# A change to a kernel

A Trainium2 kernel in raw Bass. Each change is traced through the code before it is run; then its result is given, and at the end why.

## The inputs

From the reference program:

~~~python
D_MODEL = 1024
BATCH = 1
SEQ = 256
DEPTH = 2
CHUNK = 64
Q_BLOCK = 128
N_A_LAYERS = DEPTH // 2
N_B_LAYERS = DEPTH - N_A_LAYERS
DIFF_HEADS = 8
DIFF_HEAD_DIM = D_MODEL // (2 * DIFF_HEADS)
DIFF_V_DIM = 2 * DIFF_HEAD_DIM
SB_HEADS = 16
SB_HEAD_DIM = D_MODEL // SB_HEADS
PEER_HEADS = 8
PEER_N_KEYS = 128
PEER_N_EXPERTS = PEER_N_KEYS * PEER_N_KEYS
PEER_TOPK = 16
PEER_QUERY_DIM = 128
PEER_HALF = PEER_QUERY_DIM // 2
PEER_TOKEN_BLOCK = 128
ROPE_THETA = 10000.0
LN_EPS = 1e-5
RMS_EPS = 1e-5
DEEPNORM_ALPHA = (2.0 * DEPTH) ** 0.25
DEEPNORM_BETA = (8.0 * DEPTH) ** -0.25
DEPTH_2 = 4
N_MIXERS = 3
D_FF = 4 * D_MODEL
RMS_EPS_2 = 1e-6
N_BUCKETS = 32
MAX_DISTANCE = 128
N_BIAS_HEADS = 16
A_HEADS = 16
A_HEAD_DIM = 64
IDX_HEADS = 8
IDX_DIM = 64
TOPK_MAX = 256
A_IN = A_HEADS * A_HEAD_DIM + 2 * A_HEAD_DIM + IDX_HEADS * IDX_DIM + IDX_DIM + IDX_HEADS
B_HEADS = 16
B_KV_HEADS = 4
B_HEAD_DIM = 64
WINDOW = 128
B_IN = (B_HEADS + 2 * B_KV_HEADS) * B_HEAD_DIM
def setup_inputs(seed=0):
    out = dict(first_inputs(seed))
    for name, value in second_inputs(seed + 1).items():
        if name != "x":
            out[name + "_2"] = value
    return out
def setup_inputs(seed=0):
    import zlib
    import numpy as np
    out = dict(_drawn_inputs(seed))
    spreads = {}
    factors = {'a_q_gain_2': 8.0,
     'a_k_gain_2': 8.0,
     'b_q_gain_2': 8.0,
     'b_k_gain_2': 8.0,
     'c_q_a_gain_2': 8.0,
     'c_kv_a_gain_2': 8.0,
     'c_q_gain_2': 8.0,
     'c_k_gain_2': 8.0}
    for name, (base, spread) in spreads.items():
        noise = np.random.default_rng([zlib.crc32(name.encode()), seed]).standard_normal(out[name].shape)
        drawn = base * np.exp(spread * noise) if base else spread * noise
        out[name] = __import__('jax').numpy.asarray(drawn.astype(out[name].dtype))
    for name, factor in factors.items():
        out[name] = (out[name] * factor).astype(out[name].dtype)
    return out
~~~

## The kernel

This version passes the check below. Parts that the changes do not touch are left out, as marked.

~~~python
import math
from contextlib import ExitStack
import numpy as np
import concourse.bass as bass
from concourse import mybir
F32 = mybir.dt.float32
U32 = mybir.dt.uint32
I32 = mybir.dt.int32
ALU = mybir.AluOpType
ACT = mybir.ActivationFunctionType
AX = mybir.AxisListType
P = 128
T = 256
NT = T // P
D = 1024
KB = D // P
BANK = 512
SLOTS = 4
SLOT_COLS = 512
FF = 4 * D
FB = FF // P
HD = 64
HEADS = 16
DIFF_V = 128
PEER_HEADS, PEER_KEYS, TOPK, SEL = 8, 128, 16, 128
IDX_HEADS, K_SEL = 8, 64
KV_HEADS = 4
Q_RANK, KV_RANK, NOPE, ROPE, QK = 256, 128, 64, 32, 96
WINDOW = 128
N_BUCKETS, MAX_DISTANCE = 32, 128
A_IN = HEADS * HD + 2 * HD + IDX_HEADS * HD + HD + IDX_HEADS
B_IN = (HEADS + 2 * KV_HEADS) * HD
C_IN = Q_RANK + KV_RANK + ROPE
ALPHA = 4.0 ** 0.25
LAMBDA_INIT = 0.8 - 0.6 * math.exp(-0.3 * 0)
LN_EPS = 1e-5
RMS_EPS = 1e-5
RMS_EPS_2 = 1e-6
GAIN_ROWS = 2 * 4 * KB + Q_RANK // P + KV_RANK // P
MASKED = -1e30
TAKEN = -3e38
# ... lines 42 to 44 left out
ROUNDER = 1.5 * 2 ** 23
PI_BELOW = 3.1415925
CONSTS_LOADED = 16 * 11
GATHER_SLOTS = 8
GATHER_HALF = GATHER_SLOTS // 2
INDEX_SETS = 4
GATHERS_A_PASS = INDEX_SETS * GATHER_HALF
CONST_COLS = {}
_at = 0
for _name, _width in (("identity", P), ("flip", P), ("chunk_mask", NT * T), ("causal_mask", NT * T),
                      ("window_mask", T), ("stick_mask", 384), ("later", P), ("ones", P),
# ... lines 56 to 59 left out
CONST_WIDTH = _at
SMALL_COLS = {}
# ... lines 62 to 66 left out
SMALL_WIDTH = _at
def constants():
    c = np.zeros((P, CONST_WIDTH), np.float32)
    def put(name, value):
        at, width = CONST_COLS[name]
        c[:value.shape[0], at:at + width] = value.reshape(value.shape[0], width)
# ... lines 73 to 103 left out
    def __init__(self, sem):
        self.sem, self.total = sem, 0
    def plan(self, n=1):
        before = self.total
        self.total += n
        return before
class Group:
    def __init__(self, bank, filled, freed):
        self.bank, self.filled, self.freed, self.free = bank, filled, freed, freed - 1
class Chunk:
    pass
def build(nc, A, out):
    es = ExitStack()
    with es:
        def sb(name, shape, dt=F32):
            return es.enter_context(nc.sbuf_tensor(name, shape, dt))
        def sem(name):
            return es.enter_context(nc.semaphore(name))
# ... lines 122 to 125 left out
        heads_arena = sb("heads_arena", [P, FB * T])
# ... lines 127 to 130 left out
        gathered = arena[:, :].rearrange("p (s d) -> p s d", d=D)
# ... lines 132 to 138 left out
        scratch = sb("scratch", [P, 12 * T])
# ... lines 140 to 149 left out
        rstd = sb("rstd", [P, 64])
        sums = sb("sums", [P, 64])
# ... lines 152 to 161 left out
        scores = y[:, :, 0:2048]
        cand = y[:, 0, 2048:3072], y[:, 1, 2048:3072]
        peer_k = heads_arena[:, HEADS * T:2 * HEADS * T]
        match = peer_k[:, 0:2048]
        p_at = [2048]
        def peer_tile(width, dt=F32):
            a = peer_k[:, p_at[0]:p_at[0] + width]
            p_at[0] += width
            return a if dt == F32 else a.bitcast(dt)
        top_v = peer_tile(256)
        top_i = peer_tile(256, U32)
        top_if = peer_tile(256)
        best_v = peer_tile(SEL)
        best_i = peer_tile(SEL, U32)
        part_i = peer_tile(SEL, U32)
        part_f = peer_tile(SEL)
        first_id = peer_tile(SEL)
        second_id = peer_tile(SEL)
        unused = scratch[:, 0:D]
        dots = scratch[:, D:D + SEL]
        gelu = scratch[:, D + SEL:D + 2 * SEL]
        gates = scratch[:, D + 2 * SEL:D + 4 * SEL].rearrange("p (t e) -> p t e", t=NT)
        expert = scratch[:, D + 4 * SEL:D + 6 * SEL].bitcast(U32).rearrange("p (t e) -> p t e", t=NT)
        expert_now = sb("expert_now", [P, INDEX_SETS, GATHER_HALF], U32)
        psum = [es.enter_context(nc.psum_tensor(f"psum{b}", [P, BANK], F32)) for b in range(8)]
        rel_bias = sb("rel_bias", [P, HEADS])
        bias_mirrored = heads_arena[:, 0:HEADS * T].rearrange("p (h k) -> p h k", h=HEADS)
# ... lines 189 to 191 left out
        bias_rows = nc.dram_tensor("bias_rows", (HEADS, 384), F32, kind="Internal").ap()
        def const_at(name):
            at, width = CONST_COLS[name]
            return const[:, at:at + width]
        def small_at(name):
            at, width = SMALL_COLS[name]
            return small[:, at:at + width]
        identity = const_at("identity")
# ... lines 200 to 204 left out
        def over(ap, n):
            return ap.unsqueeze(1).broadcast_to([ap.shape[0], n, ap.shape[1]])
        def each(ap, n):
            return ap.unsqueeze(2).broadcast_to([ap.shape[0], ap.shape[1], n])
        psum_filled = [sem(f"psum_filled{b}") for b in range(8)]
        psum_freed = [sem(f"psum_freed{b}") for b in range(8)]
        weight_loaded = [sem(f"weight_loaded{s}") for s in range(SLOTS)]
        weight_used = [sem(f"weight_used{s}") for s in range(SLOTS)]
        gather_landed = [sem(f"gather_landed{s}") for s in range(GATHER_SLOTS)]
# ... lines 214 to 221 left out
        dve_step = sem("dve_step")
# ... lines 223 to 243 left out
        gate_asked = Counter(sem("gate_asked"))
        gate_given = Counter(sem("gate_given"))
        routed = Counter(sem("routed"))
        dots_ready = Counter(sem("dots_ready"))
        gelu_ready = Counter(sem("gelu_ready"))
        expert_copied = Counter(sem("expert_copied"))
        slot_free = Counter(sem("slot_free"))
        hidden_step = sem("hidden_step")
        fills, frees = [0] * 8, [0] * 8
        slot_uses, slot_release = [0] * SLOTS, [None] * SLOTS
        uses_signalled = [0] * SLOTS
        turn = [0]
        def group(bank, times=1, fill=True):
            g = Group(bank, fills[bank] + 1, frees[bank] + 1)
            fills[bank] += times if fill else 0
            frees[bank] += times
            return g
# ... lines 261 to 270 left out
        def column_chunks(matrix, n):
            v = matrix.rearrange("(k p) n -> p k n", p=P)
            return [(v[:, :, at:min(at + SLOT_COLS, n)], KB, min(SLOT_COLS, n - at)) for at in range(0, n, SLOT_COLS)]
# ... lines 274 to 303 left out
            def __init__(self, parts):
                self.groups = [(srcs, dst, group(n % 8)) for n, (srcs, dst) in enumerate(parts)]
                self.last = self.groups[-1][2]
        def turn_to(src, dst, blocks=KB, width=P):
            parts = []
            for t in range(NT):
                for b in range(0, blocks, 4):
                    n = min(4, blocks - b)
                    parts.append(([src[:, t, (b + j) * width:(b + j + 1) * width] for j in range(n)],
                                  dst[0:width, b:b + n, t * P:(t + 1) * P]))
            return parts
# ... lines 315 to 324 left out
            def __init__(self):
                n = HEADS
                self.log0, self.sp0, self.w0 = stick_log_ready.plan(n), stick_sp_ready.plan(n), stick_w_ready.plan(n)
                self.e0, self.a0, self.done0 = stick_e_ready.plan(n), stick_a_ready.plan(n), unit_done.plan(n)
                self.s = [group(u % 2) for u in range(n)]
                self.t = [group(2 + u % 2) for u in range(n)]
                self.v = [[group(4 + 2 * h + t, fill=False) for t in range(NT)] for h in range(2)]
        class Index:
            def __init__(self):
                self.used0 = relu_used.plan(NT * IDX_HEADS)
                self.s = [group(u % 4) for u in range(NT * IDX_HEADS)]
# ... lines 336 to 363 left out
        class Peer:
            def __init__(self, layer):
# ... lines 366 to 368 left out
                                      for b in range(0, PEER_HEADS, 4)])
                self.q = ProjectionT(column_chunks(A["peer_w_q"][layer], D))
                self.s = [[group(4 * t + b) for b in range(4)] for t in range(NT)]
                self.gate0, self.routed0 = gate_asked.plan(NT), routed.plan(NT)
                gate_given.plan(NT)
                self.dots0 = dots_ready.plan(NT)
                gelu_ready.plan(NT)
                self.copied0 = expert_copied.plan(NT * 2 * (SEL // GATHER_HALF))
                self.gather0 = slot_free.plan(NT * 2 * SEL)
        slot_free.plan(0)
        k96 = y[:, :, HEADS * QK:2 * HEADS * QK]
        x_loaded_turn = Turn(turn_to(x, xT))
        diff_in = Projection(column_chunks(A["w_qkv_a"][0], 3 * D))
# ... lines 382 to 463 left out
            def half(h):
                return slice(HD * (h % 2), HD * (h % 2) + HD)
# ... lines 466 to 479 left out
        KINDS = ("selected", "window", "latent")
        def unit(u):
            return u % HEADS, u // HEADS, (u // HEADS + 1) * P
# ... lines 483 to 485 left out
            def load_small(name, src):
                at, width = SMALL_COLS[name]
                sp.dma_start(small[:, at:at + width], src.partition_broadcast(P)).then_inc(consts_loaded, 16)
            def load_weights(p):
                for c in p.chunks:
                    if c.after:
                        sp.wait_ge(*c.after)
                    sp.dma_start(c.view, c.src).then_inc(weight_loaded[c.slot], 16)
            def load_ln(k):
                if k:
                    sp.wait_ge(x_ready.sem, ln_x[k])
                sp.dma_start(ln_gb[:, 0, :], A["ln_g"][k // 2, k % 2].partition_broadcast(P)).then_inc(ln_loaded, 16)
                sp.dma_start(ln_gb[:, 1, :], A["ln_b"][k // 2, k % 2].partition_broadcast(P)).then_inc(ln_loaded, 16)
            def load_keys(layer):
                for c in range(2):
                    sp.dma_start(sub_keys[:, :, c * HD:(c + 1) * HD],
                                 A["peer_sub_keys"][layer, :, c].rearrange("h k d -> k h d")).then_inc(keys_loaded, 16)
# ... lines 503 to 553 left out
        def _(pe):
            def bank_free(g):
                if g.free > 0:
                    pe.wait_ge(psum_freed[g.bank], g.free)
            def copied(g):
                pe.wait_ge(psum_freed[g.bank], g.freed)
# ... lines 560 to 616 left out
            def stick_attend(s):
                q, k, v = heads_of("stick")
                later, ones = const_at("later"), const_at("ones")
                for i in range(HEADS + 2):
                    if i < HEADS:
                        g = s.s[i]
                        bank_free(g)
                        half = slice(HD * (i % 2), HD * (i % 2) + HD)
                        pe.matmul(psum[g.bank][:, 0:T], kT[half, i // 2, 0:P], qT[half, i // 2, :], start=True, stop=True)
                        pe.matmul(psum[g.bank][:, T:384], kT[half, i // 2, P:T], qT[half, i // 2, P:T], start=True, stop=True)\
                            .then_inc(psum_filled[g.bank], 1)
                    if 0 <= i - 1 < HEADS:
                        u = i - 1
                        g = s.t[u]
                        pe.wait_ge(stick_sp_ready.sem, s.sp0 + u + 1)
                        bank_free(g)
                        sp_ = stick_sp[:, u % 2, :]
                        pe.matmul(psum[g.bank][:, 0:P], later, sp_[:, 0:P], start=True, stop=True)
                        pe.matmul(psum[g.bank][:, P:T], later, sp_[:, P:T], start=True, stop=False)
                        pe.matmul(psum[g.bank][:, P:T], ones, sp_[:, T:384], start=False, stop=True)
                        pe.matmul(psum[g.bank][:, T:384], later, sp_[:, T:384], start=True, stop=True)\
                            .then_inc(psum_filled[g.bank], 1)
                    if 0 <= i - 2 < HEADS:
                        u = i - 2
                        g0, g1 = s.v[u // 8]
                        pe.wait_ge(stick_a_ready.sem, s.a0 + u + 1)
                        if u % 8 == 0:
                            bank_free(g0)
                            bank_free(g1)
                        a = stick_a[:, u % 2, :]
                        at = slice(u % 8 * HD, u % 8 * HD + HD)
                        pe.matmul(psum[g0.bank][:, at], a[:, 0:P], v(u, 0), start=True, stop=True)
                        pe.matmul(psum[g1.bank][:, at], a[:, P:T], v(u, 0), start=True, stop=False)
                        pe.matmul(psum[g1.bank][:, at], a[:, T:384], v(u, 1), start=False, stop=True)\
                            .then_inc(unit_done.sem, 1)
            def peer(p, x_value):
                pe.wait_ge(x_ready.sem, x_value)
                turns(p.x_turn)
                pe.wait_ge(keys_loaded, 32 * (p.layer + 1))
                turns(p.key_turn)
                copied(p.x_turn.last)
                project_turned(p.q)
                copied(p.q.last)
                copied(p.key_turn.last)
                for t in range(NT):
                    for b in range(4):
                        g = p.s[t][b]
                        bank_free(g)
                        for j in range(4):
                            h, c = b % 2 * 4 + j, b // 2
                            mm = pe.matmul(psum[g.bank][:, j * P:(j + 1) * P], qT[c * HD:(c + 1) * HD, h, t * P:(t + 1) * P],
                                           keysT[c * HD:(c + 1) * HD, h, :], start=True, stop=True)
                        mm.then_inc(psum_filled[g.bank], 1)
            def index_scores(index):
                for i, g in enumerate(index.s):
                    h, t = i % IDX_HEADS, i // IDX_HEADS
                    half = slice(HD * (h % 2), HD * (h % 2) + HD)
                    bank_free(g)
                    pe.matmul(psum[g.bank][:, 0:(t + 1) * P], qT[half, KB + h // 2, t * P:(t + 1) * P],
                              kT[half, 1, 0:(t + 1) * P], start=True, stop=True).then_inc(psum_filled[g.bank], 1)
            def mlp(l):
                pe.wait_ge(in_ready.sem, l.mlp_h_ready + 1)
# ... lines 679 to 769 left out
        def _(act):
            def filled(g):
                act.wait_ge(psum_filled[g.bank], g.filled)
            def turns(turn, scales=None):
                for n, (srcs, dst, g) in enumerate(turn.groups):
                    filled(g)
                    w = srcs[0].shape[0]
                    src = psum[g.bank][0:dst.shape[0], 0:w * len(srcs)].rearrange("p (b t) -> p b t", t=w)
                    act.activation(dst, src, ACT.Copy, scale=scales[n] if scales else 1.0).then_inc(psum_freed[g.bank], 1)
            def outputs(p, to):
                for c in p.chunks:
                    for _, at, w, t, g in c.blocks:
                        filled(g)
                        act.activation(to(t, at, w), psum[g.bank][:, 0:w], ACT.Copy).then_inc(psum_freed[g.bank], 1)
            def root(k, n):
                act.wait_ge(root_asked.sem, k + 1)
                act.activation(root_out[:, 0:n], root_in[:, 0:n], ACT.Sqrt).then_inc(root_given.sem, 1)
# ... lines 787 to 819 left out
            def peer(p):
                turns(p.x_turn)
                turns(p.key_turn)
                for c in p.q.chunks:
                    for _, b, g in c.blocks:
                        filled(g)
                        act.activation(qT[:, b:b + 2, :], psum[g.bank][:, :].rearrange("p (b t) -> p b t", b=2), ACT.Copy)\
                            .then_inc(psum_freed[g.bank], 1)
                for t in range(NT):
                    for b in range(4):
                        g = p.s[t][b]
                        filled(g)
                        act.activation(scores[:, t, b * BANK:(b + 1) * BANK], psum[g.bank][:, :], ACT.Copy)\
                            .then_inc(psum_freed[g.bank], 1)
                for t in range(NT):
                    act.wait_ge(gate_asked.sem, p.gate0 + t + 1)
                    act.activation(gates[:, t, :], gates[:, t, :], ACT.Exp).then_inc(gate_given.sem, 1)
                    act.wait_ge(dots_ready.sem, p.dots0 + t + 1)
                    act.activation(gelu[:, :], dots[:, :], ACT.Gelu).then_inc(gelu_ready.sem, 1)
            def squares(base):
                for t in range(NT):
                    act.activation(o[:, t, D:2 * D], x[:, t, :], ACT.Square, accum_out=sums[:, t:t + 1])\
                        .then_inc(squares_summed.sem, 1)
# ... lines 843 to 930 left out
        def _(dve):
            steps = [0]
            def then(ins):
                steps[0] += 1
                ins.then_inc(dve_step, 1)
                dve.wait_ge(dve_step, steps[0])
            def filled(g):
                dve.wait_ge(psum_filled[g.bank], g.filled)
            def copied(g):
                dve.wait_ge(psum_freed[g.bank], g.freed)
            def roots(k, n):
                dve.wait_ge(root_given.sem, k + 1)
                then(dve.reciprocal(rstd[:, 0:n], root_out[:, 0:n]))
# ... lines 944 to 953 left out
            def rotate(v, n, width, c, s):
                r = work[:, 0:n * width].rearrange("p (n d) -> p n d", d=width)
                half = width // 2
                dve.tensor_tensor(r[:, :, 0:half], v[:, :, half:width], over(s[:, 0:half], n), ALU.mult)
                then(dve.tensor_tensor(r[:, :, half:width], v[:, :, 0:half], over(s[:, half:width], n), ALU.mult))
                then(dve.tensor_tensor(v, v, over(c, n), ALU.mult))
                then(dve.tensor_tensor(v, v, r, ALU.add))
# ... lines 961 to 1006 left out
            def add_to_x(p, scale):
                for c in p.chunks:
                    for _, at, w, t, g in c.blocks:
                        filled(g)
                        dve.scalar_tensor_tensor(x[:, t, at:at + w], x[:, t, at:at + w], scale, psum[g.bank][:, 0:w],
                                                 ALU.mult, ALU.add).then_inc(psum_freed[g.bank], 1)
                copied(p.last)
# ... lines 1014 to 1027 left out
                        then(last)
                last.then_inc(x_ready.sem, 1)
                dve.wait_ge(x_ready.sem, ln_x[k] + 1)
            def route(p, t):
                copied(p.s[t][3])
                for hc in range(2 * PEER_HEADS):
                    s = scores[:, t, hc * PEER_KEYS:(hc + 1) * PEER_KEYS]
                    for n in range(0, TOPK, 8):
                        v8, i8 = (a[:, hc * TOPK + n:hc * TOPK + n + 8] for a in (top_v, top_i))
                        then(dve.max(v8, s))
                        then(dve.max_index(i8, v8, s))
                        if n == 0:
                            then(dve.match_replace(s, v8, s, TAKEN))
                then(dve.tensor_copy(top_if, top_i))
                tops, ids = (a.rearrange("p (c h k) -> p h c k", h=PEER_HEADS, c=2) for a in (top_v, top_if))
                for n in range(2):
                    hs = slice(4 * n, 4 * n + 4)
                    then(dve.tensor_tensor(cand[n].rearrange("p (h a b) -> p h a b", h=4, a=TOPK),
                                           tops[:, hs, 0, :].unsqueeze(3).broadcast_to([P, 4, TOPK, TOPK]),
                                           tops[:, hs, 1, :].unsqueeze(2).broadcast_to([P, 4, TOPK, TOPK]), ALU.add))
                for h in range(PEER_HEADS):
                    s = cand[h // 4][:, h % 4 * 256:(h % 4 + 1) * 256]
                    for n in range(0, TOPK, 8):
                        v8, i8 = (a[:, h * TOPK + n:h * TOPK + n + 8] for a in (best_v, best_i))
                        then(dve.max(v8, s))
                        then(dve.max_index(i8, v8, s))
                        if n == 0:
                            then(dve.match_replace(s, v8, s, TAKEN))
                m3 = match.rearrange("p (r a) -> p r a", a=TOPK)
                m4 = match.rearrange("p (h r a) -> p h r a", h=PEER_HEADS, a=TOPK)
                for c, (op, amount, to) in enumerate(((ALU.logical_shift_right, 4, first_id), (ALU.bitwise_and, 15, second_id))):
                    then(dve.tensor_single_scalar(part_i, best_i, amount, op))
                    then(dve.tensor_copy(part_f, part_i))
                    then(dve.tensor_tensor(m3, each(part_f, TOPK), over(const_at("iota"), SEL), ALU.is_equal))
                    then(dve.tensor_tensor(m4, m4, ids[:, :, c, :].unsqueeze(2).broadcast_to([P, PEER_HEADS, TOPK, TOPK]), ALU.mult))
                    then(dve.tensor_reduce(to, m3, AX.X, ALU.add))
                dve.scalar_tensor_tensor(expert[:, t, :], first_id, float(PEER_KEYS), second_id, ALU.mult, ALU.add)\
                    .then_inc(routed.sem, 1)
                best = best_v.rearrange("p (h r) -> p h r", r=TOPK)
                gate = gates[:, t, :].rearrange("p (h r) -> p h r", r=TOPK)
                dve.tensor_tensor(gate, best, best[:, :, 0:1].broadcast_to([P, PEER_HEADS, TOPK]), ALU.subtract)\
                    .then_inc(gate_asked.sem, 1)
                dve.wait_ge(gate_given.sem, p.gate0 + t + 1)
                then(dve.tensor_reduce(sums[:, 0:PEER_HEADS], gate, AX.X, ALU.add))
                then(dve.reciprocal(sums[:, 0:PEER_HEADS], sums[:, 0:PEER_HEADS]))
                then(dve.tensor_tensor(gate, gate, each(sums[:, 0:PEER_HEADS], TOPK), ALU.mult))
            def experts(p, t):
                n0 = p.gather0 + 2 * t * SEL
                landed0 = 16 * ((n0) // GATHER_SLOTS)
                with dve.Fori(0, SEL // GATHER_SLOTS) as i:
                    for s in range(GATHER_SLOTS):
                        dve.wait_ge(gather_landed[s], i * 16 + (landed0 + 16))
                        dve.wait_ge(slot_free.sem, i * GATHER_SLOTS + (GATHER_SLOTS + n0 + s))
                        dve.scalar_tensor_tensor(unused[:, :], gathered[:, s, :], 1.0, x[:, t, :], ALU.mult, ALU.mult,
                                                 accum_out=dots[:, bass.ds(i * GATHER_SLOTS + s, 1)]).then_inc(slot_free.sem, 1)
                n1 = n0 + SEL
                dve.wait_ge(slot_free.sem, GATHER_SLOTS + n1)
                dve.tensor_scalar(x[:, t, :], x[:, t, :], ALPHA, None, ALU.mult).then_inc(dots_ready.sem, 1)
                dve.wait_ge(gelu_ready.sem, p.dots0 + t + 1)
                then(dve.tensor_tensor(dots[:, :], gelu[:, :], gates[:, t, :], ALU.mult))
                landed1 = 16 * (n1 // GATHER_SLOTS)
                with dve.Fori(0, SEL // GATHER_SLOTS) as i:
                    for s in range(GATHER_SLOTS):
                        dve.wait_ge(gather_landed[s], i * 16 + (landed1 + 16))
                        dve.wait_ge(slot_free.sem, i * GATHER_SLOTS + (GATHER_SLOTS + n1 + s))
                        dve.scalar_tensor_tensor(x[:, t, :], gathered[:, s, :], dots[:, bass.ds(i * GATHER_SLOTS + s, 1)],
                                                 x[:, t, :], ALU.mult, ALU.add).then_inc(slot_free.sem, 1)
                dve.wait_ge(slot_free.sem, GATHER_SLOTS + n1 + SEL)
            def peer(p):
                for t in range(NT):
                    route(p, t)
                    experts(p, t)
            def stick_attend(s):
                for i in range(HEADS + 3):
                    if i < HEADS:
                        filled(s.s[i])
                        dve.wait_ge(stick_log_ready.sem, s.log0 + i + 1)
                        if i >= 2:
                            dve.wait_ge(stick_a_ready.sem, s.a0 + i - 1)
                            filled(s.t[i - 2])
                        z, w = psum[s.s[i].bank][:, 0:384], stick_w[:, i % 2, :]
                        then(dve.scalar_tensor_tensor(w, z, 0.0, stick_log[:, i % 2, :], ALU.max, ALU.add))
                        dve.tensor_tensor(stick_sp[:, i % 2, :], w, stick_mask, ALU.mult).then_inc(stick_sp_ready.sem, 1)
                        dve.wait_ge(stick_sp_ready.sem, s.sp0 + i + 1)
                        dve.tensor_tensor(w, z, w, ALU.subtract).then_inc(psum_freed[s.s[i].bank], 1)
                    if 0 <= i - 1 < HEADS:
                        u = i - 1
                        w = stick_w[:, u % 2, :]
                        copied(s.s[u])
                        filled(s.t[u])
                        dve.tensor_tensor(w, w, psum[s.t[u].bank][:, 0:384], ALU.subtract).then_inc(psum_freed[s.t[u].bank], 1)
                    if i >= 3 and (i - 2) % 8 == 0:
                        n = (i - 2) // 8 - 1
                        dve.wait_ge(unit_done.sem, s.done0 + 8 * (n + 1))
                        for t, g in enumerate(s.v[n]):
                            dve.tensor_copy(o[:, t, n * BANK:(n + 1) * BANK], psum[g.bank][:, :]).then_inc(psum_freed[g.bank], 1)
# ... lines 1124 to 1183 left out
            def prepare_latent(l):
# ... lines 1185 to 1227 left out
                dve.tensor_copy(top8[:, 0:2], pos_f[:, :]).then_inc(in_ready.sem, 1)
            dve.memset(top8[:, :], 0.0).then_inc(slot_free.sem, GATHER_SLOTS)
            dve.memset(neg_sink[:, :], 0.0).then_inc(hidden_step, 1)
            dve.wait_ge(consts_loaded, CONSTS_LOADED)
            l4 = small_at("lambda_qk").rearrange("p (a b d) -> p a b d", a=2, b=2)
            l2 = work[:, 0:2 * HD].rearrange("p (a d) -> p a d", a=2)
            then(dve.tensor_tensor(l2, l4[:, :, 0, :], l4[:, :, 1, :], ALU.mult))
            dve.tensor_reduce(lam[:, 0:2], l2, AX.X, ALU.add).then_inc(lambda_asked, 1)
            dve.wait_ge(lambda_given, 1)
            then(dve.tensor_tensor(lam[:, 4:5], lam[:, 3:4], lam[:, 2:3], ALU.subtract))
# ... lines 1238 to 1270 left out
            for l in layers:
# ... lines 1272 to 1288 left out
                for half, gs in enumerate(l.down.groups):
                    for t, g in enumerate(gs):
                        filled(g)
                        part = x[:, t, half * BANK:(half + 1) * BANK]
                        dve.tensor_tensor(part, part, psum[g.bank][:, :], ALU.add).then_inc(psum_freed[g.bank], 1)
        @block.gpsimd
        def _(pool):
            def gathers(p, t):
                for n, table in enumerate((A["peer_u"], A["peer_v"])):
                    rows = table.rearrange("l e d -> (l e) d")
                    n0 = p.gather0 + (2 * t + n) * SEL
                    copied0 = n0 // GATHER_HALF
                    def fetch_indices(at, b):
                        pool.tensor_copy(expert_now[:, b % INDEX_SETS, :], expert[:, t, bass.ds(at, GATHER_HALF)])\
                            .then_inc(expert_copied.sem, 1)
                    def half_ring(i, b, more):
                        pool.wait_ge(slot_free.sem, i * GATHERS_A_PASS + (n0 + (b + 1) * GATHER_HALF))
                        pool.wait_ge(expert_copied.sem, i * INDEX_SETS + (copied0 + b + 1))
                        if more:
                            fetch_indices(i * GATHERS_A_PASS + (b + 1) * GATHER_HALF, b + 1)
                        for j in range(GATHER_HALF):
                            s = b % 2 * GATHER_HALF + j
                            pool.indirect_dma_start(gathered[:, s, :], None, rows,
                                                    bass.IndirectOffsetOnAxis(ap=expert_now[:, b % INDEX_SETS, j:j + 1], axis=0),
                                                    element_offset=p.layer * PEER_KEYS * PEER_KEYS * D)\
                                .then_inc(gather_landed[s], 16)
                    pool.wait_ge(slot_free.sem, n0 + GATHER_HALF)
                    pool.wait_ge(routed.sem, p.routed0 + t + 1)
                    fetch_indices(0, 0)
                    passes = SEL // GATHERS_A_PASS
                    with pool.Fori(0, passes - 1) as i:
                        for b in range(INDEX_SETS):
                            half_ring(i, b, True)
                    for b in range(INDEX_SETS):
                        half_ring(passes - 1, b, b < INDEX_SETS - 1)
            def unit_masks(l):
                for u in range(NT * HEADS):
                    h, t, nk = unit(u)
                    if u >= 3:
                        pool.wait_ge(psum_freed[l.att.s[u - 3].bank], l.att.s[u - 3].freed)
                    other = sel_mask[:, t, 0:nk] if l.kind == 0 else const_at("window_mask")[:, T - nk:T]
                    pool.tensor_tensor(masks3[:, u % 3, 0:nk], bias8[:, h, T - nk:T], other, ALU.add).then_inc(mask_ready.sem, 1)
            for t in range(NT):
                gathers(peer0, t)
            for u in range(HEADS):
                pool.wait_ge(stick_e_ready.sem, stick.e0 + u + 1)
                if u >= 2:
                    pool.wait_ge(unit_done.sem, stick.done0 + u - 1)
# ... lines 1337 to 1347 left out
_RENAMED = {"positions_2": "positions", "rel_bias_2": "rel_bias", "norm_mix_2": "norm_mix", "norm_mlp_2": "norm_mlp",
# ... lines 1349 to 1353 left out
def kernel(**inputs):
# ... lines 1355 to 1360 left out
    for name, value in list(inputs.items()) + [("const", constants())]:
        a = _np.ascontiguousarray(value)
        arrays[f"in_{name}"] = a
        args[_RENAMED.get(name, name)] = nc.dram_tensor(f"in_{name}", a.shape, _mybir.dt.from_np(a.dtype),
                                                        kind="ExternalInput").ap()
    out = nc.dram_tensor("out_y", (1, T, D), F32, kind="ExternalOutput").ap()
# ... lines 1367 to 1370 left out
~~~

## The check

Each version is built for the chip and then run in the instruction-level simulator with its race detector on. The run must end, and the outputs must be finite and agree with the reference within bounds. A version can fail by a data race, a semaphore race, a deadlock, NaN or inf, wrong values, a read of memory that it has not written, or a refusal by the build. The simulator fills memory that was never written with NaN and refuses most reads of bytes that still belong to an earlier tile.

## Change 1, to the kernel above

~~~diff
--- before.py
+++ after.py
@@ -49,6 +49,7 @@
 GATHER_HALF = GATHER_SLOTS // 2
 INDEX_SETS = 4
 GATHERS_A_PASS = INDEX_SETS * GATHER_HALF
+assert GATHERS_A_PASS == TOPK
 CONST_COLS = {}
 _at = 0
 for _name, _width in (("identity", P), ("flip", P), ("chunk_mask", NT * T), ("causal_mask", NT * T),
@@ -162,8 +163,8 @@
         scores = y[:, :, 0:2048]
         cand = y[:, 0, 2048:3072], y[:, 1, 2048:3072]
         peer_k = heads_arena[:, HEADS * T:2 * HEADS * T]
-        match = peer_k[:, 0:2048]
-        p_at = [2048]
+        match = peer_k[:, 0:2 * TOPK * TOPK]
+        p_at = [2 * TOPK * TOPK]
         def peer_tile(width, dt=F32):
             a = peer_k[:, p_at[0]:p_at[0] + width]
             p_at[0] += width
@@ -173,15 +174,15 @@
         top_if = peer_tile(256)
         best_v = peer_tile(SEL)
         best_i = peer_tile(SEL, U32)
-        part_i = peer_tile(SEL, U32)
-        part_f = peer_tile(SEL)
-        first_id = peer_tile(SEL)
-        second_id = peer_tile(SEL)
-        unused = scratch[:, 0:D]
+        part_i = peer_tile(2 * TOPK, U32)
+        part_f = peer_tile(2 * TOPK)
+        numbers = peer_tile(2 * TOPK)
+        unused = scratch[:, 0:D], heads_arena[:, 2 * HEADS * T - D:2 * HEADS * T]
         dots = scratch[:, D:D + SEL]
         gelu = scratch[:, D + SEL:D + 2 * SEL]
         gates = scratch[:, D + 2 * SEL:D + 4 * SEL].rearrange("p (t e) -> p t e", t=NT)
         expert = scratch[:, D + 4 * SEL:D + 6 * SEL].bitcast(U32).rearrange("p (t e) -> p t e", t=NT)
+        diagonal = scratch[:, D + 6 * SEL:D + 6 * SEL + GATHER_HALF * P].rearrange("p (j k) -> p j k", j=GATHER_HALF)
         expert_now = sb("expert_now", [P, INDEX_SETS, GATHER_HALF], U32)
         psum = [es.enter_context(nc.psum_tensor(f"psum{b}", [P, BANK], F32)) for b in range(8)]
         rel_bias = sb("rel_bias", [P, HEADS])
@@ -248,6 +249,9 @@
         gelu_ready = Counter(sem("gelu_ready"))
         expert_copied = Counter(sem("expert_copied"))
         slot_free = Counter(sem("slot_free"))
+        value_mixed = Counter(sem("value_mixed"))
+        weights_ready = Counter(sem("weights_ready"))
+        diagonal_ready = Counter(sem("diagonal_ready"))
         hidden_step = sem("hidden_step")
         fills, frees = [0] * 8, [0] * 8
         slot_uses, slot_release = [0] * SLOTS, [None] * SLOTS
@@ -369,12 +373,16 @@
                                       for b in range(0, PEER_HEADS, 4)])
                 self.q = ProjectionT(column_chunks(A["peer_w_q"][layer], D))
                 self.s = [[group(4 * t + b) for b in range(4)] for t in range(NT)]
-                self.gate0, self.routed0 = gate_asked.plan(NT), routed.plan(NT)
+                self.gate0, self.routed0 = gate_asked.plan(NT), routed.plan(NT * PEER_HEADS)
                 gate_given.plan(NT)
                 self.dots0 = dots_ready.plan(NT)
                 gelu_ready.plan(NT)
                 self.copied0 = expert_copied.plan(NT * 2 * (SEL // GATHER_HALF))
                 self.gather0 = slot_free.plan(NT * 2 * SEL)
+                self.mixed0 = value_mixed.plan(NT * SEL)
+                self.weights0 = weights_ready.plan(NT)
+                self.diagonal0 = diagonal_ready.plan(NT * SEL // 2)
+                self.mixed = [[group(2 * t + half) for half in range(2)] for t in range(NT)]
         slot_free.plan(0)
         k96 = y[:, :, HEADS * QK:2 * HEADS * QK]
         x_loaded_turn = Turn(turn_to(x, xT))
@@ -667,6 +675,25 @@
                             mm = pe.matmul(psum[g.bank][:, j * P:(j + 1) * P], qT[c * HD:(c + 1) * HD, h, t * P:(t + 1) * P],
                                            keysT[c * HD:(c + 1) * HD, h, :], start=True, stop=True)
                         mm.then_inc(psum_filled[g.bank], 1)
+                for t in range(NT):
+                    mix(p, t)
+            def mix(p, t):
+                n1, d0 = p.gather0 + (2 * t + 1) * SEL, p.diagonal0 + t * SEL // 2
+                def ring(i, first=False, last=False):
+                    for j in range(GATHER_HALF):
+                        s = 2 * j + 1
+                        pe.wait_ge(gather_landed[s], i * 16 + (16 * (n1 // GATHER_SLOTS) + 16))
+                        pe.wait_ge(diagonal_ready.sem, i * GATHER_HALF + (d0 + j + 1))
+                        for half, g in enumerate(p.mixed[t]):
+                            mm = pe.matmul(psum[g.bank][:, :], diagonal[:, j, :], gathered[:, s, half * BANK:(half + 1) * BANK],
+                                           start=first and j == 0, stop=last and j == GATHER_HALF - 1)
+                        mm.then_inc(value_mixed.sem, 2)
+                for g in p.mixed[t]:
+                    bank_free(g)
+                ring(0, first=True)
+                with pe.Fori(1, SEL // GATHER_SLOTS - 1) as i:
+                    ring(i)
+                ring(SEL // GATHER_SLOTS - 1, last=True)
             def index_scores(index):
                 for i, g in enumerate(index.s):
                     h, t = i % IDX_HEADS, i // IDX_HEADS
@@ -836,6 +863,12 @@
                     act.activation(gates[:, t, :], gates[:, t, :], ACT.Exp).then_inc(gate_given.sem, 1)
                     act.wait_ge(dots_ready.sem, p.dots0 + t + 1)
                     act.activation(gelu[:, :], dots[:, :], ACT.Gelu).then_inc(gelu_ready.sem, 1)
+                    act.wait_ge(weights_ready.sem, p.weights0 + t + 1)
+                    with act.Fori(0, SEL // GATHER_SLOTS) as i:
+                        for j in range(GATHER_HALF):
+                            act.wait_ge(value_mixed.sem, i * GATHER_SLOTS + (p.mixed0 + t * SEL + 2 * (j + 1)))
+                            act.activation(diagonal[:, j, :], identity, ACT.Copy,
+                                           scale=dots[:, bass.ds(i * GATHER_SLOTS + (2 * j + 1), 1)]).then_inc(diagonal_ready.sem, 1)
             def squares(base):
                 for t in range(NT):
                     act.activation(o[:, t, D:2 * D], x[:, t, :], ACT.Square, accum_out=sums[:, t:t + 1])\
@@ -934,6 +967,12 @@
                 steps[0] += 1
                 ins.then_inc(dve_step, 1)
                 dve.wait_ge(dve_step, steps[0])
+            def mark(ins):
+                steps[0] += 1
+                ins.then_inc(dve_step, 1)
+                return steps[0]
+            def need(step):
+                dve.wait_ge(dve_step, step)
             def filled(g):
                 dve.wait_ge(psum_filled[g.bank], g.filled)
             def copied(g):
@@ -1028,75 +1067,107 @@
                         then(last)
                 last.then_inc(x_ready.sem, 1)
                 dve.wait_ge(x_ready.sem, ln_x[k] + 1)
-            def route(p, t):
-                copied(p.s[t][3])
-                for hc in range(2 * PEER_HEADS):
-                    s = scores[:, t, hc * PEER_KEYS:(hc + 1) * PEER_KEYS]
+            def route(p, t, h):
+                tops, places = (a.rearrange("p (h c k) -> p h c k", c=2, k=TOPK) for a in (top_v, top_i))
+                s = [scores[:, t, (c * PEER_HEADS + h) * PEER_KEYS:(c * PEER_HEADS + h + 1) * PEER_KEYS] for c in range(2)]
+                def top(chains):
                     for n in range(0, TOPK, 8):
-                        v8, i8 = (a[:, hc * TOPK + n:hc * TOPK + n + 8] for a in (top_v, top_i))
-                        then(dve.max(v8, s))
-                        then(dve.max_index(i8, v8, s))
+                        found = [mark(dve.max(v[:, n:n + 8], row)) for row, v, _ in chains]
+                        for (row, v, i), m in zip(chains, found):
+                            need(m)
+                            last = mark(dve.max_index(i[:, n:n + 8], v[:, n:n + 8], row))
                         if n == 0:
-                            then(dve.match_replace(s, v8, s, TAKEN))
-                then(dve.tensor_copy(top_if, top_i))
-                tops, ids = (a.rearrange("p (c h k) -> p h c k", h=PEER_HEADS, c=2) for a in (top_v, top_if))
-                for n in range(2):
-                    hs = slice(4 * n, 4 * n + 4)
-                    then(dve.tensor_tensor(cand[n].rearrange("p (h a b) -> p h a b", h=4, a=TOPK),
-                                           tops[:, hs, 0, :].unsqueeze(3).broadcast_to([P, 4, TOPK, TOPK]),
-                                           tops[:, hs, 1, :].unsqueeze(2).broadcast_to([P, 4, TOPK, TOPK]), ALU.add))
-                for h in range(PEER_HEADS):
-                    s = cand[h // 4][:, h % 4 * 256:(h % 4 + 1) * 256]
-                    for n in range(0, TOPK, 8):
-                        v8, i8 = (a[:, h * TOPK + n:h * TOPK + n + 8] for a in (best_v, best_i))
-                        then(dve.max(v8, s))
-                        then(dve.max_index(i8, v8, s))
-                        if n == 0:
-                            then(dve.match_replace(s, v8, s, TAKEN))
-                m3 = match.rearrange("p (r a) -> p r a", a=TOPK)
-                m4 = match.rearrange("p (h r a) -> p h r a", h=PEER_HEADS, a=TOPK)
-                for c, (op, amount, to) in enumerate(((ALU.logical_shift_right, 4, first_id), (ALU.bitwise_and, 15, second_id))):
-                    then(dve.tensor_single_scalar(part_i, best_i, amount, op))
-                    then(dve.tensor_copy(part_f, part_i))
-                    then(dve.tensor_tensor(m3, each(part_f, TOPK), over(const_at("iota"), SEL), ALU.is_equal))
-                    then(dve.tensor_tensor(m4, m4, ids[:, :, c, :].unsqueeze(2).broadcast_to([P, PEER_HEADS, TOPK, TOPK]), ALU.mult))
-                    then(dve.tensor_reduce(to, m3, AX.X, ALU.add))
-                dve.scalar_tensor_tensor(expert[:, t, :], first_id, float(PEER_KEYS), second_id, ALU.mult, ALU.add)\
-                    .then_inc(routed.sem, 1)
+                            need(last)
+                            for row, v, _ in chains:
+                                last = mark(dve.match_replace(row, v[:, n:n + 8], row, TAKEN))
+                            need(last)
+                    return last
+                last = top([(s[c], tops[:, h, c, :], places[:, h, c, :]) for c in range(2)])
+                candidates = cand[h // 4][:, h % 4 * 256:(h % 4 + 1) * 256]
+                summed = mark(dve.tensor_tensor(candidates.rearrange("p (a b) -> p a b", a=TOPK), each(tops[:, h, 0, :], TOPK),
+                                                over(tops[:, h, 1, :], TOPK), ALU.add))
+                need(last)
+                ids = top_if[:, h * 2 * TOPK:(h + 1) * 2 * TOPK].rearrange("p (c k) -> p c k", c=2)
+                mark(dve.tensor_copy(ids, places[:, h, :, :]))
+                need(summed)
+                best = slice(h * TOPK, (h + 1) * TOPK)
+                need(top([(candidates, best_v[:, best], best_i[:, best])]))
+                for c, (op, amount) in enumerate(((ALU.logical_shift_right, 4), (ALU.bitwise_and, 15))):
+                    last = mark(dve.tensor_single_scalar(part_i[:, c * TOPK:(c + 1) * TOPK], best_i[:, best], amount, op))
+                need(last)
+                then(dve.tensor_copy(part_f, part_i))
+                m = match.rearrange("p (c r a) -> p c r a", c=2, a=TOPK)
+                then(dve.tensor_tensor(match.rearrange("p (r a) -> p r a", a=TOPK), each(part_f, TOPK),
+                                       over(const_at("iota"), 2 * TOPK), ALU.is_equal))
+                then(dve.tensor_tensor(m, m, ids.unsqueeze(2).broadcast_to([P, 2, TOPK, TOPK]), ALU.mult))
+                then(dve.tensor_reduce(numbers, match.rearrange("p (r a) -> p r a", a=TOPK), AX.X, ALU.add))
+                dve.scalar_tensor_tensor(expert[:, t, best], numbers[:, 0:TOPK], float(PEER_KEYS), numbers[:, TOPK:2 * TOPK],
+                                         ALU.mult, ALU.add).then_inc(routed.sem, 1)
+                dve.wait_ge(routed.sem, p.routed0 + t * PEER_HEADS + h + 1)
+            def gate(p, t):
                 best = best_v.rearrange("p (h r) -> p h r", r=TOPK)
-                gate = gates[:, t, :].rearrange("p (h r) -> p h r", r=TOPK)
-                dve.tensor_tensor(gate, best, best[:, :, 0:1].broadcast_to([P, PEER_HEADS, TOPK]), ALU.subtract)\
+                g = gates[:, t, :].rearrange("p (h r) -> p h r", r=TOPK)
+                dve.tensor_tensor(g, best, best[:, :, 0:1].broadcast_to([P, PEER_HEADS, TOPK]), ALU.subtract)\
                     .then_inc(gate_asked.sem, 1)
                 dve.wait_ge(gate_given.sem, p.gate0 + t + 1)
-                then(dve.tensor_reduce(sums[:, 0:PEER_HEADS], gate, AX.X, ALU.add))
+                then(dve.tensor_reduce(sums[:, 0:PEER_HEADS], g, AX.X, ALU.add))
                 then(dve.reciprocal(sums[:, 0:PEER_HEADS], sums[:, 0:PEER_HEADS]))
-                then(dve.tensor_tensor(gate, gate, each(sums[:, 0:PEER_HEADS], TOPK), ALU.mult))
-            def experts(p, t):
-                n0 = p.gather0 + 2 * t * SEL
-                landed0 = 16 * ((n0) // GATHER_SLOTS)
-                with dve.Fori(0, SEL // GATHER_SLOTS) as i:
+                then(dve.tensor_tensor(g, g, each(sums[:, 0:PEER_HEADS], TOPK), ALU.mult))
+            def products(p, t, h):
+                n0 = p.gather0 + 2 * t * SEL + h * TOPK
+                with dve.Fori(0, TOPK // GATHER_SLOTS) as i:
                     for s in range(GATHER_SLOTS):
-                        dve.wait_ge(gather_landed[s], i * 16 + (landed0 + 16))
-                        dve.wait_ge(slot_free.sem, i * GATHER_SLOTS + (GATHER_SLOTS + n0 + s))
-                        dve.scalar_tensor_tensor(unused[:, :], gathered[:, s, :], 1.0, x[:, t, :], ALU.mult, ALU.mult,
-                                                 accum_out=dots[:, bass.ds(i * GATHER_SLOTS + s, 1)]).then_inc(slot_free.sem, 1)
-                n1 = n0 + SEL
-                dve.wait_ge(slot_free.sem, GATHER_SLOTS + n1)
+                        dve.wait_ge(gather_landed[s], i * 16 + (16 * (n0 // GATHER_SLOTS) + 16))
+                        dve.wait_ge(slot_free.sem, i * GATHER_SLOTS + (GATHER_SLOTS + n0 + s - 1))
+                        dve.scalar_tensor_tensor(unused[s % 2], gathered[:, s, :], 1.0, x[:, t, :], ALU.mult, ALU.mult,
+                                                 accum_out=dots[:, bass.ds(i * GATHER_SLOTS + (h * TOPK + s), 1)])\
+                            .then_inc(slot_free.sem, 1)
+            def weigh(p, t):
+                dve.wait_ge(slot_free.sem, GATHER_SLOTS + p.gather0 + (2 * t + 1) * SEL)
                 dve.tensor_scalar(x[:, t, :], x[:, t, :], ALPHA, None, ALU.mult).then_inc(dots_ready.sem, 1)
                 dve.wait_ge(gelu_ready.sem, p.dots0 + t + 1)
-                then(dve.tensor_tensor(dots[:, :], gelu[:, :], gates[:, t, :], ALU.mult))
-                landed1 = 16 * (n1 // GATHER_SLOTS)
-                with dve.Fori(0, SEL // GATHER_SLOTS) as i:
-                    for s in range(GATHER_SLOTS):
-                        dve.wait_ge(gather_landed[s], i * 16 + (landed1 + 16))
+                dve.tensor_tensor(dots[:, :], gelu[:, :], gates[:, t, :], ALU.mult).then_inc(weights_ready.sem, 1)
+                dve.wait_ge(weights_ready.sem, p.weights0 + t + 1)
+            def mix(p, t, h):
+                n1 = p.gather0 + (2 * t + 1) * SEL + h * TOPK
+                with dve.Fori(0, TOPK // GATHER_SLOTS) as i:
+                    for s in range(0, GATHER_SLOTS, 2):
+                        dve.wait_ge(gather_landed[s], i * 16 + (16 * (n1 // GATHER_SLOTS) + 16))
                         dve.wait_ge(slot_free.sem, i * GATHER_SLOTS + (GATHER_SLOTS + n1 + s))
-                        dve.scalar_tensor_tensor(x[:, t, :], gathered[:, s, :], dots[:, bass.ds(i * GATHER_SLOTS + s, 1)],
-                                                 x[:, t, :], ALU.mult, ALU.add).then_inc(slot_free.sem, 1)
-                dve.wait_ge(slot_free.sem, GATHER_SLOTS + n1 + SEL)
+                        dve.scalar_tensor_tensor(x[:, t, :], gathered[:, s, :],
+                                                 dots[:, bass.ds(i * GATHER_SLOTS + (h * TOPK + s), 1)],
+                                                 x[:, t, :], ALU.mult, ALU.add).then_inc(slot_free.sem, 2)
+            def add_mixed(p, t):
+                dve.wait_ge(value_mixed.sem, GATHER_SLOTS + p.mixed0 + (t + 1) * SEL)
+                dve.wait_ge(slot_free.sem, GATHER_SLOTS + p.gather0 + (2 * t + 2) * SEL)
+                for half, g in enumerate(p.mixed[t]):
+                    part = x[:, t, half * BANK:(half + 1) * BANK]
+                    dve.tensor_tensor(part, part, psum[g.bank][:, :], ALU.add).then_inc(psum_freed[g.bank], 1)
             def peer(p):
-                for t in range(NT):
-                    route(p, t)
-                    experts(p, t)
+                copied(p.s[0][3])
+                route(p, 0, 0)
+                for h in range(PEER_HEADS):
+                    if h + 1 < PEER_HEADS:
+                        route(p, 0, h + 1)
+                    products(p, 0, h)
+                gate(p, 0)
+                weigh(p, 0)
+                copied(p.s[1][3])
+                for h in range(PEER_HEADS):
+                    mix(p, 0, h)
+                    route(p, 1, h)
+                dve.wait_ge(diagonal_ready.sem, p.diagonal0 + SEL // 2)
+                products(p, 1, 0)
+                add_mixed(p, 0)
+                for h in range(1, PEER_HEADS):
+                    products(p, 1, h)
+                gate(p, 1)
+                weigh(p, 1)
+                for h in range(PEER_HEADS):
+                    mix(p, 1, h)
+                add_mixed(p, 1)
+                for g in p.mixed[1]:
+                    copied(g)
             def stick_attend(s):
                 for i in range(HEADS + 3):
                     if i < HEADS:
@@ -1228,6 +1299,7 @@
                 dve.tensor_copy(top8[:, 0:2], pos_f[:, :]).then_inc(in_ready.sem, 1)
             dve.memset(top8[:, :], 0.0).then_inc(slot_free.sem, GATHER_SLOTS)
             dve.memset(neg_sink[:, :], 0.0).then_inc(hidden_step, 1)
+            dve.memset(rstd[:, :], 0.0).then_inc(value_mixed.sem, GATHER_SLOTS)
             dve.wait_ge(consts_loaded, CONSTS_LOADED)
             l4 = small_at("lambda_qk").rearrange("p (a b d) -> p a b d", a=2, b=2)
             l2 = work[:, 0:2 * HD].rearrange("p (a d) -> p a d", a=2)
@@ -1297,12 +1369,15 @@
                 for n, table in enumerate((A["peer_u"], A["peer_v"])):
                     rows = table.rearrange("l e d -> (l e) d")
                     n0 = p.gather0 + (2 * t + n) * SEL
+                    mixed0 = p.mixed0 + t * SEL
                     copied0 = n0 // GATHER_HALF
                     def fetch_indices(at, b):
                         pool.tensor_copy(expert_now[:, b % INDEX_SETS, :], expert[:, t, bass.ds(at, GATHER_HALF)])\
                             .then_inc(expert_copied.sem, 1)
-                    def half_ring(i, b, more):
+                    def half_ring(i, b, more=True, mixed=False):
                         pool.wait_ge(slot_free.sem, i * GATHERS_A_PASS + (n0 + (b + 1) * GATHER_HALF))
+                        if mixed:
+                            pool.wait_ge(value_mixed.sem, i * GATHERS_A_PASS + (mixed0 + (b + 1) * GATHER_HALF))
                         pool.wait_ge(expert_copied.sem, i * INDEX_SETS + (copied0 + b + 1))
                         if more:
                             fetch_indices(i * GATHERS_A_PASS + (b + 1) * GATHER_HALF, b + 1)
@@ -1312,15 +1387,23 @@
                                                     bass.IndirectOffsetOnAxis(ap=expert_now[:, b % INDEX_SETS, j:j + 1], axis=0),
                                                     element_offset=p.layer * PEER_KEYS * PEER_KEYS * D)\
                                 .then_inc(gather_landed[s], 16)
+                    def next_head(i, b):
+                        if b == INDEX_SETS - 1:
+                            pool.wait_ge(routed.sem, i + (p.routed0 + t * PEER_HEADS + 2))
                     pool.wait_ge(slot_free.sem, n0 + GATHER_HALF)
-                    pool.wait_ge(routed.sem, p.routed0 + t + 1)
+                    pool.wait_ge(routed.sem, p.routed0 + t * PEER_HEADS + 1)
+                    if n == 0 and n0 > 0:
+                        pool.wait_ge(value_mixed.sem, mixed0 + GATHER_HALF)
                     fetch_indices(0, 0)
-                    passes = SEL // GATHERS_A_PASS
-                    with pool.Fori(0, passes - 1) as i:
+                    for b in range(INDEX_SETS):
+                        next_head(0, b)
+                        half_ring(0, b, mixed=(n == 1 or b < 2))
+                    with pool.Fori(1, PEER_HEADS - 1) as i:
                         for b in range(INDEX_SETS):
-                            half_ring(i, b, True)
+                            next_head(i, b)
+                            half_ring(i, b, mixed=(n == 1))
                     for b in range(INDEX_SETS):
-                        half_ring(passes - 1, b, b < INDEX_SETS - 1)
+                        half_ring(PEER_HEADS - 1, b, more=(b < INDEX_SETS - 1), mixed=(n == 1))
             def unit_masks(l):
                 for u in range(NT * HEADS):
                     h, t, nk = unit(u)
~~~

### Trace

1. Hunks in order.
- An assert that `GATHERS_A_PASS` (4*4) equals `TOPK` (16).
- `match` shrinks to 512 columns. `part_i`, `part_f` and `numbers` are 32 wide. `unused` becomes a pair, and `diagonal` is a new view in `scratch`.
- New counters `value_mixed`, `weights_ready`, `diagonal_ready`.
- `Peer.__init__`: `routed` planned 16 per layer, the new counters planned, and `self.mixed` taken on banks 0,1 (t=0) and 2,3 (t=1).
- PE: new `mix`, with diagonal matmuls over the odd slots.
- ACT: fills `diagonal` from `identity` scaled by a `dots` column.
- DVE: `mark`/`need`, routing per head, `products`, `weigh`, `mix` over even slots, `add_mixed`, a new order in `peer`, and a memset of `rstd` giving `value_mixed` 8.
- Pool: extra waits on `value_mixed`, and `routed` per head.

2. Space. `peer_k` offsets: match 0-512, top_v 768, top_i 1024, top_if 1280, best_v 1408, best_i 1536, part_i 1568, part_f 1600, numbers 1632. `unused[1]` is heads_arena 7168-8192, which is peer_k 3072-4096, so it is clear of 1632. `diagonal` covers scratch 1792-2304 of 3072, and `expert` ends at 1792. Other views of `scratch` and `heads_arena` lie in left-out lines, so nothing is claimed about them.

3. Slot ring. Is a slot refilled before its reader is done? `slot_free` starts at 8. Products add 1 per slot; DVE `mix` adds 2 on slots 0,2,4,6, so 8 per ring. PE adds 2 to `value_mixed` on slots 1,3,5,7, so also 8 per ring. For the t=0 value pass (n0=128), i=0, b=2, the pool waits `slot_free` >= 140 and `value_mixed` >= 12. The first means 8+128+4, slots 0 and 2 read; the second means 8+4, slots 1 and 3 read. A middle trip i=3, b=1 waits `value_mixed` >= 56, which is 48 past the initial 8, six rings' worth; its gathers are number 52 on, ring 6 upper half, whose predecessors belong to ring 5. That fits. In the last trip i=7, b=3 the wait is 128, fifteen rings done, and ring 15 is being filled. For t=1, n=0, mixed0=128, b=0 and b=1 wait 132 and 136; 136 is every t=0 mix. Closed by `mixed=(n == 1 or b < 2)`.

4. Diagonal. ACT waits `i * GATHER_SLOTS + ... + 2 * (j + 1)`. At i=0, j=0 that is 2, met by the initial 8. At i=1, j=0 it is 10, the first PE matmul pair done, so diagonal 0 is free. At i=15, j=3 it is 128, met by ring 14's last. PE waits `diagonal_ready` >= 4i+j+1, matching ACT's single increments. Could PE and the DVE memset meet one wait alternately? PE's first increment needs `diagonal_ready`, which needs ACT past value 2, which only the memset can give; the increments are chained.

5. `products` waits one less than before and so leaves one instruction in flight. Consecutive ones write `unused[0]` and `unused[1]`, and separate `dots` columns. `products(p, 1, 0)` overwrites `dots` columns ACT read for t=0; `diagonal_ready >= diagonal0 + 64` precedes it. DVE's own `mix` reads are earlier in its strict FIFO, and the wait at 8+n0-1 leaves at most the last `mix` incomplete. With increments of 2 the value before that last one is 8+n0-2, so the wait actually demands it finished.

6. `route`. `found` marks both max results, and each is needed before its max_index. `need(last)` stands before and after match_replace. `summed` reads `tops` only after both n=8 maxima were needed. `ids` is copied after `need(last)`, and later needs cover it. The layout (h c k) is used consistently for tops, places and ids. Scores index c*8+h agrees with the PE's `h, c = b % 2 * 4 + j, b // 2`. Pool's `next_head` at b=3 waits routed0+i+2 before fetching head i+1, while DVE routes h+1 before `products(h)`; no cycle there.

7. Accumulation. Each half has its own bank, started once by `first and j == 0`. The loop matmuls have start False, and the last ring stops. `bank_free` on banks 0,1 demands that ACT copied the t=0 scores, so no collision with those copies. `add_mixed(0)` waits `value_mixed` >= 136 and reads banks 0,1, and PE's next `mix` writes 2,3. These are different banks, which the Trainium skill's PSUM page allows.

8. Bookkeeping of the new bank groups. `self.mixed = [[group(2 * t + half) for half in range(2)] ...]` uses the default `fill=True`, so `fills[bank] += 1` for banks 0, 1, 2 and 3. Which instruction raises `psum_filled` for them? PE `mix` ends in `mm.then_inc(value_mixed.sem, 2)` only, and ACT and DVE do not raise `psum_filled` in the new lines. The stick groups `v`, likewise signalled by another semaphore (`unit_done`), are taken with `fill=False`. So the plan counts one fill per bank that never happens. `frees` is right: `add_mixed` raises `psum_freed` once per bank.

9. Follow it. Let F be the true count of bank 0 when peer0 ends; the plan holds F+1. The next filled group there gets `filled` = F+2. PE passes `bank_free` (freed is exact), fills it, and the semaphore becomes F+1. Its reader waits `psum_filled[0] >= F+2`. Could a later fill lift it? The next group on bank 0 has `free` equal to this group's `freed`, and PE's `bank_free` waits for exactly the release the stalled reader owes. Printed users after peer0 include `stick.s` on banks 0 and 1 (`filled(s.s[i])` on DVE, and `bank_free(g)` on PE at i=2) and `stick.t` on 2 and 3. Projections, planned in left-out lines, may meet it even sooner. Since the pool runs `gathers(peer0, t)` before the stick loop, stick follows peer0, and the monotonic free counts need planning in that order.

10. Remaining places. The `rstd` memset precedes later DVE steps in FIFO order, with `then` waits on later instructions between. `weigh` scales x after all products are counted, and `add_mixed(1)` is followed by `copied(g)` for both banks. Nothing further is found there.

11. Weighing. The peer phase of layer 0 appears to complete with correct ordering. The first filled group on banks 0-3 after it must wait for a fill that no instruction signals, on every schedule. The forecast is that the reader stalls, PE stalls behind it, and the run stops in a deadlock.

Verdict before the run: it deadlocks (chance of passing: 3 in 100).

### Result

The version deadlocked.

~~~text
DeadlockException: Deadlock detected!
simulate(): machine quiescent with 19 timeline(s) still parked — deadlock:
  core 0 I-10413: parked on SemWait { wait: SyncWait { sync_type: semaphore, id: 100, ant_name: Some("psum_filled0"), wait_mode: sem_ge_imm, wait_value: Some(27), wait_reg: None }, receive_overhead_ns: 11 }
  core 0 I-104: parked on SemWait { wait: SyncWait { sync_type: semaphore, id: 101, ant_name: Some("psum_filled1"), wait_mode: sem_ge_imm, wait_value: Some(24), wait_reg: None }, receive_overhead_ns: 0 }
  core 0 I-1106: parked on SemWait { wait: SyncWait { sync_type: semaphore, id: 111, ant_name: Some("psum_freed3"), wait_mode: sem_ge_imm, wait_value: Some(22), wait_reg: None }, receive_overhead_ns: 12 }
  core 0 I-16639: parked on SemWait { wait: SyncWait { sync_type: semaphore, id: 158, ant_name: Some("stick_e_ready"), wait_mode: sem_ge_imm, wait_value: Some(1), wait_reg: None }, receive_overhead_ns: 35 }
  core 0 I-5181: parked on SemWait { wait: SyncWait { sync_type: semaphore, id: 100, ant_name: Some("psum_filled0"), wait_mode: sem_ge_imm, wait_value: Some(23), wait_reg: None }, receive_overhead_ns: 8 }
[cut]
~~~

## Trying a fix

Steps 8 and 9 found it: `self.mixed` counts a fill that PE `mix` never signals. The waits for `psum_filled0` at 23 and 27 and for `psum_filled1` at 24 fit that inflated plan; the wait for `psum_freed3` at 22 is likely a follower. The cut message names no source lines.

~~~diff
--- before.py
+++ after.py
@@ -383,5 +383,5 @@
                 self.weights0 = weights_ready.plan(NT)
                 self.diagonal0 = diagonal_ready.plan(NT * SEL // 2)
-                self.mixed = [[group(2 * t + half) for half in range(2)] for t in range(NT)]
+                self.mixed = [[group(2 * t + half, fill=False) for half in range(2)] for t in range(NT)]
         slot_free.plan(0)
         k96 = y[:, :, HEADS * QK:2 * HEADS * QK]
~~~

With `fill=False` the planned fills of banks 0 to 3 equal the increments PE gives, while `frees` still counts the release by each `add_mixed`. That is how the stick groups `v` are planned. `value_mixed` already orders the read, so no wait is lost. The risk is a fault the stall hid: a race in the reuse of `scratch` or `heads_arena` after the peer phase, or in the second peer layer, whose surroundings are left out. Chance of passing: 86 in 100.

The patched version passed the check.

The run confirms that one `fill=False` is enough for the program to end with right values in the simulator; the patched version was not run on a chip. The patch cures the fault and adds no wait, since it only lowers planned counts. It gives up no part of the change. The `psum_freed3` wait remains a likely follower, and the hidden race that the forecast feared in left-out lines did not show. The printed lines show no other place to mend.

## Why change 1 failed

The rule comes from the kernel's own planner: each fill that `group` plans needs one increment of that bank's `psum_filled`. Before the change, the printed groups signalled on another semaphore, the stick groups `v`, were taken with `fill=False`, so plan and count agreed. A chip would hang as well, since the debugging page of the Trainium skill names unsatisfiable semaphore waits as a cause of hangs; not run.

The trace in hindsight. The forecast was right. Step 8 decided it, by asking which instruction raises `psum_filled` for the new groups, and step 9 followed it to the stalled reader.

Step 3 holds when recounted. The seed 8 plus 16 rings of 8 is 136. In the i=3, b=1 trip, half-ring 4*3+1=13 is the upper half of ring 6, counted from 0, and the wait at 56 covers rings 0 to 5.

Steps 2 and 9 met left-out views and projections. The patched version passed, so no fault in space, ring or diagonal order showed in the simulator.

To carry over. When a change adds a PSUM group whose completion is signalled only on another semaphore, check that the planner's fill count is not advanced for it, and check the fill and free counts separately.
